# A change to a kernel

A Trainium2 kernel in raw Bass. Each change is traced through the code before it is run; then its result is given, and at the end why.

## The inputs

From the reference program:

~~~python
D_MODEL = 1024
BATCH = 1
SEQ = 128
DEPTH = 1
DEC_BATCH = 1
DEC_SEQ = 1024
PAST_LEN = 128
GRID_W = 64
CHUNK = 128
EPS = 1e-6
SSD_HEADS = 8
SSD_HEADDIM = 64
SSD_WIDTH = SSD_HEADS * SSD_HEADDIM
SSD_GROUPS = 2
SSD_STATE = 128
SSD_CONV = 5
XBC_DIM = SSD_WIDTH + 2 * SSD_GROUPS * SSD_STATE
RET_HEADS = 8
RET_KDIM = 64
RET_VDIM = 64
RET_QK_WIDTH = RET_HEADS * RET_KDIM
RET_V_WIDTH = RET_HEADS * RET_VDIM
ROPE_BASE = 10000.0
MIX_WIDTH = SSD_WIDTH + RET_V_WIDTH
PROJ_WIDTH = SSD_WIDTH + XBC_DIM + 2 * SSD_HEADS + 2 * RET_QK_WIDTH + 2 * RET_V_WIDTH
PEER_HEADS = 8
PEER_NKEYS = 128
PEER_EXPERTS = PEER_NKEYS * PEER_NKEYS
PEER_QDIM = 256
PEER_HALF = PEER_QDIM // 2
PEER_TOPK = 16
PEER_BLOCK = 128
kernel_name = 'hybrid_ssd_retention_peer_diffusion_step'
~~~

The reference program's inputs, by name, type and shape:

~~~text
x_prompt: float32 [1, 128, 1024]
x_sample: float32 [1, 1024, 1024]
state_ssd_fwd: float32 [1, 1, 8, 64, 128]
state_ssd_bwd: float32 [1, 1, 8, 64, 128]
state_ret_fwd: float32 [1, 1, 8, 64, 64]
state_ret_bwd: float32 [1, 1, 8, 64, 64]
c: float32 [1, 1024]
c_ctx: float32 [1024]
w_mod: float32 [1, 1024, 6144]
b_mod: float32 [1, 6144]
ln1_w: float32 [1, 1024]
w_in: float32 [1, 1024, 3600]
conv_w: float32 [1, 5, 1024]
conv_b: float32 [1, 1024]
dt_bias_f: float32 [1, 8]
dt_bias_b: float32 [1, 8]
a_log_f: float32 [1, 8]
a_log_b: float32 [1, 8]
d_skip: float32 [1, 8]
ssm_norm_w: float32 [1, 512]
ret_logit_f: float32 [1, 8]
ret_logit_b: float32 [1, 8]
ret_gn_w: float32 [1, 512]
ret_gn_b: float32 [1, 512]
w_out: float32 [1, 1024, 1024]
ln2_w: float32 [1, 1024]
peer_wq: float32 [1, 1024, 2048]
peer_keys: float32 [1, 8, 2, 128, 128]
peer_u: float32 [1, 16384, 1024]
peer_v: float32 [1, 16384, 1024]
lnf_w: float32 [1024]
~~~

## The kernel

This version passes the check below. Parts that the changes do not touch are left out, as marked.

~~~python
from contextlib import ExitStack
import numpy as np
import concourse.bass as bass
from concourse import mybir
F32 = mybir.dt.float32
F32R = mybir.dt.float32r
U32 = mybir.dt.uint32
ALU = mybir.AluOpType
ACT = mybir.ActivationFunctionType
AXX = mybir.AxisListType.X
UPTO = 99
P = 128
D = 1024
KD = D // P
# ... lines 15 to 17 left out
DENSE = NT - GT
TE = DENSE * P
HEADS = 8
# ... lines 21 to 28 left out
NKEY = 128
TOPK = 16
NSEL = HEADS * TOPK
NEG = -1e30
LOW = -3.0e38
class Chain:
    def __init__(self, eng, sem):
        self.eng, self.sem, self.base, self.n, self.per = eng, sem, 0, 0, None
    def step(self, n):
# ... lines 38 to 40 left out
        if self.per is None:
# ... lines 42 to 226 left out
def project_in(nc, g):
# ... lines 228 to 233 left out
    with ExitStack() as ctx:
# ... lines 235 to 428 left out
        def _(dve):
            dve.sem_inc(pre_free, 2)
            dve.sem_inc(acc_free, 2)
            def rest_x(n, s):
                dve.wait_ge(wx_hi_ready, n + 1)
                dve.tensor_tensor(wx_lo[s][:], wx[s][:], f(wx_hi[s][:]), ALU.subtract).then_inc(wx_lo_ready, 1)
            def rest_t(j):
                dve.wait_ge(wt_hi_ready, j + 1)
                dve.tensor_tensor(wt_lo[j % 2][:], wt[j % 2][:], f(wt_hi[j % 2][:]), ALU.subtract).then_inc(wt_lo_ready, 1)
            for q in range(T // TG):
                cols = slice(q * TG, (q + 1) * TG)
                dve.wait_ge(h_hi_ready, q + 1)
                dve.tensor_tensor(g.hT_lo[:, :, cols], g.hT[:, :, cols], f(h_hi[:, :, cols]), ALU.subtract).then_inc(h_lo_ready, 1)
# ... lines 442 to 465 left out
            dve.tensor_tensor(wd_lo[:], wd[:], f(wd_hi[:]), ALU.subtract).then_inc(wd_lo_ready, 1)
# ... lines 467 to 489 left out
def decay_terms(nc, g):
    with ExitStack() as ctx:
# ... lines 492 to 533 left out
        def _(dve):
# ... lines 535 to 543 left out
            own.link(dve.tensor_scalar(c[:], w[:], 1.0, None, ALU.subtract))
# ... lines 545 to 561 left out
            own.link(dve.tensor_tensor(c[:], g.ps[2][:, 0:16 * NR].rearrange("p (r c) -> p r c", r=NR), cum[:], ALU.subtract))
# ... lines 563 to 594 left out
def backward_states(nc, g):
    with ExitStack() as ctx:
# ... lines 597 to 661 left out
        def _(dve):
# ... lines 663 to 665 left out
            def step(n, s, t, a, b):
# ... lines 667 to 677 left out
                own.link(dve.tensor_tensor(v4(out, 0), v4(rp[:], 0), v4(rt[:], 0), ALU.subtract))
# ... lines 679 to 717 left out
def forward_scan(nc, g):
    with ExitStack() as ctx:
# ... lines 720 to 839 left out
        def _(dve):
# ... lines 841 to 850 left out
            def step(n, s, seq, b):
# ... lines 852 to 892 left out
                link(dve.tensor_tensor(h8(r[:]), h8(r[:]), heads_bcast(mean[:]), ALU.subtract))
# ... lines 894 to 910 left out
                link(dve.tensor_tensor(r[:], r[:], gb[:], ALU.add))
                link(dve.tensor_tensor(ycat[:, W_:], r[:], gate[:, 1, :], ALU.mult))
                dve.sem_inc(ycat_ready, 1)
            def mix(n, s):
                dve.wait_ge(out_done, n + 1)
                gain = lambda q: g1[:, bass.ds((n + 7) // 8, 1), q * 512:(q + 1) * 512].rearrange("p o (k c) -> p (o k) c", c=P)
                for q in range(2):
                    dve.tensor_tensor(gained[:, 4 * q:4 * q + 4, :], g.ps[6 + q][:].rearrange("p (k c) -> p k c", c=P), gain(q), ALU.mult).then_inc(mixchain, 1)
                dve.wait_ge(mixchain, n * 3 + 2)
                dve.tensor_tensor(xt[s][:].rearrange("p (k c) -> p k c", c=P), xt[s][:].rearrange("p (k c) -> p k c", c=P), gained, ALU.add).then_inc(mixchain, 1)
                dve.wait_ge(mixchain, n * 3 + 3)
                dve.sem_inc(mixed, 1)
            steps(dve, step)
            mix(NT - 1, 0)
        @block.tensor
        def _(pe):
            pe.wait_ge(small, 7 * 16)
            def step(n, s, seq, b):
                first = isinstance(n, int)
                pe.wait_ge(loaded[s], (n // 2) * 80 + 80)
                if not first:
                    pe.wait_ge(state_ready, n)
                qk = W_ + 2 * P
                for gr in range(2):
                    mm = pe.matmul(g.ps[4][:, gr * P:(gr + 1) * P], bc[s][:, gr, :], bc[s][:, 2 + gr, :], start=True, stop=True)
                mm.then_inc(st_done, 1)
                for c in range(16):
                    mm = pe.transpose(g.ps[c // 4][0:HD, (c % 4) * P:(c % 4 + 1) * P], rec[s][:, qk + c * HD:qk + (c + 1) * HD], g.ident[:])
                mm.then_inc(qkT_done, 1)
                for q in range(4):
                    if q == 3:
                        pe.wait_ge(qkT_ready, n * 4 + 4)
                    segment(pe, g, q, g.ps[(5, 6, 7, 0)[q]], n).then_inc(seg_done, 1)
                for h in range(HEADS):
                    mm = pe.matmul(g.ps[1 + h // 4][:, (h % 4) * P:(h % 4 + 1) * P], qkT[:, 8 + h, :], qkT[:, h, :], start=True, stop=True)
                mm.then_inc(sr_done, 1)
                pe.wait_ge(dec_ready, n * 4 + 1)
                if not first:
                    project(n - 1)
                if not first:
                    pe.wait_ge(out_stored, 64)
                pe.wait_ge(zeroed, 1)
                for gr in range(2):
                    c = bc[s][:, 2 + gr, :]
                    cols = slice(gr * 256, (gr + 1) * 256)
                    pe.matmul(g.ps[3][:, cols], c, sf[:, cols], start=True, stop=True)
                    pe.matmul(g.ps[5][:, cols], c, g.SB[:, bass.ds(b, 1), cols].rearrange("p o c -> p (o c)"), start=True, stop=True)
                pe.wait_ge(M_ready, n + 1)
                if not first:
                    pe.wait_ge(mixed, n + 2)
                for h in range(HEADS):
                    cols = slice(h * HD, (h + 1) * HD)
                    mm = pe.matmul(g.ps[6][:, cols], M[:, h, :], rec[s][:, cols], start=True, stop=True)
                mm.then_inc(ssd_done, 1)
                pe.wait_ge(weighed, n * 3 + 3)
                for h in range(HEADS):
                    pe.matmul(g.ps[(7, 0)[h // 4]][:, (h % 4) * P:(h % 4 + 1) * P], qkT[:, h, :],
                              sr[:, h].rearrange("p f d -> p (f d)"), start=True, stop=True)
                pe.wait_ge(Mr_ready, n + 1)
                for h in range(HEADS):
                    cols = slice(h * HD, (h + 1) * HD)
                    mm = pe.matmul(g.ps[4][:, cols], Mr[:, h, :], zvg[s][:, W_ + h * HD:W_ + (h + 1) * HD], start=True, stop=True)
                mm.then_inc(ret_done, 1)
                for gr in range(2):
                    cols = slice(gr * 256, (gr + 1) * 256)
                    pe.matmul(g.ps[1][:, cols], rec[s][:, W_ + gr * P:W_ + (gr + 1) * P], xw[:, cols], start=True, stop=True)
                for h in range(HEADS):
                    cols = slice(h * HD, (h + 1) * HD)
                    k = rec[s][:, qk + W_ + h * HD:qk + W_ + (h + 1) * HD]
                    mm = pe.matmul(g.ps[2][0:HD, cols], k, vw[:, cols], start=True, stop=True)
                mm.then_inc(new_states, 1)
            def project(n):
                pe.wait_ge(ycat_ready, n + 1)
                for k in range(KD):
                    mm = pe.transpose(g.ps[(3, 5)[k // 4]][:, (k % 4) * P:(k % 4 + 1) * P], ycat[:, k * P:(k + 1) * P], g.ident[:])
                mm.then_inc(yT_done, 1)
                pe.wait_ge(yT_ready, n + 1)
                for q in range(2):
                    for k in range(KD):
                        mm = pe.matmul(g.ps[6 + q][:], yT[:, k, :], wo[:, k, q * 512:(q + 1) * 512], start=(k == 0), stop=(k == KD - 1))
# ... lines 991 to 997 stand in the diff
            z = dve.max(best_of(i)[:, 8 * r:8 * r + 8], values(i))
        link(z)
        dve.memset(pad[:], 0.0)
        for i in range(lists):
            z = dve.max_index(place_of(i)[:, 8 * r:8 * r + 8], best_of(i)[:, 8 * r:8 * r + 8], values(i))
        link(z)
        if r == 0:
            dve.memset(pad[:], 0.0)
# ... lines 1006 to 1011 stand in the diff
    f = lambda ap: ap.bitcast(F32)
    with ExitStack() as ctx:
        sb = lambda n, s, d=F32: ctx.enter_context(nc.sbuf_tensor(n, s, d))
        sems = []
        sem = lambda n: new_sem(nc, ctx, f"sl_{n}", sems)
        hg_hi, hg_lo = sb("hg_hi", [P, KD, GT * P], F32R), sb("hg_lo", [P, KD, GT * P], F32R)
        w, w_lo = zip(*(twin(nc, ctx, f"wq{i}", [P, KD, P]) for i in range(2)))
        w_hi = [sb(f"wq_hi{i}", [P, KD, P], F32R) for i in range(2)]
        pad = sb("slpad", [P, 1])
        qT = [g.big[:, 4608 + i * T:4608 + (i + 1) * T] for i in range(2)]
        sc = [g.big[:, 4608 + (2 + i) * T:4608 + (3 + i) * T] for i in range(2)]
        keys = g.big[:, 4608 + 4 * T:4608 + 4 * T + NL * NKEY].rearrange("p (h c) -> p h c", h=NL)
        keys_in, w_loaded = sem("keys"), [sem("w0"), sem("w1")]
        h_hi_ready, h_lo_ready, w_hi_ready, w_lo_ready = sem("hhi"), sem("hlo"), sem("whi"), sem("wlo")
        q_done, q_copied, s_done, s_copied, searched = sem("q"), sem("qc"), sem("s"), sem("sc"), sem("searched")
        turned, rows_copied, chain = sem("turned"), sem("rows"), sem("chain")
        ctx.callback(clear_sems, nc, sems)
        block = ctx.enter_context(nc.Block())
        halves = lambda j: (g.hT[:, j, 0:GT * P], g.hT[:, j, GT * P:T])
        @block.sync
        def _(sp):
            for j in range(2):
                sp.dma_start(w[j][:], g.wq_blocks[j]).then_inc(w_loaded[j], 16)
            sp.dma_start(keys, g.keys_T).then_inc(keys_in, 16)
            for j in range(2, NL):
                sp.wait_ge(q_done, 3 * (j - 1))
                sp.dma_start(w[j % 2][:], g.wq_blocks[j]).then_inc(w_loaded[j % 2], 16)
        @block.scalar
        def _(act):
            def split_w(j):
                act.wait_ge(w_loaded[j % 2], 16 * (j // 2 + 1))
                act.activation(w_hi[j % 2][:], w[j % 2][:], ACT.Copy).then_inc(w_hi_ready, 1)
            def copy_scores(j):
                for m in range(3):
                    act.wait_ge(s_done, 3 * j + m + 1)
                    if m == 0 and j >= 2:
                        act.wait_ge(searched, j - 1)
                    act.activation(sc[j % 2][:, m * 3 * P:(m + 1) * 3 * P], g.ps[6 + (3 * j + m) % 2][:, 0:3 * P], ACT.Copy).then_inc(s_copied, 1)
            split_w(0)
            for k in range(KD):
                few, many = halves(k)
                act.activation(hg_hi[:, k, :], few, ACT.Copy)
                act.activation(g.h_hi[:, k, :], many, ACT.Copy).then_inc(h_hi_ready, 1)
            split_w(1)
            for j in range(NL):
                for c, (a, b) in enumerate(CH):
                    act.wait_ge(q_done, 3 * j + c + 1)
                    if c == 0 and j >= 2:
                        act.wait_ge(s_done, 3 * (j - 1))
                    act.activation(qT[j % 2][:, a:b], g.ps[3 * (j % 2) + c][:, 0:b - a], ACT.Copy).then_inc(q_copied, 1)
                if j >= 1:
                    copy_scores(j - 1)
                if j + 2 < NL:
                    split_w(j + 2)
            copy_scores(NL - 1)
            for q in range(GT):
                for i in range(2):
                    act.wait_ge(turned, 2 * q + i + 1)
                    act.activation(g.hrow[:, q, i * 512:(i + 1) * 512], g.ps[2 * q + i][:], ACT.Copy).then_inc(rows_copied, 1)
        @block.gpsimd
        def _(pool):
            for j in range(NL):
                pool.wait_ge(w_hi_ready, j + 1)
                pool.tensor_tensor(w_lo[j % 2][:], w[j % 2][:], f(w_hi[j % 2][:]), ALU.subtract).then_inc(w_lo_ready, 1)
        @block.vector
        def _(dve):
            own = Chain(dve, chain)
            for k in range(KD):
                few, many = halves(k)
                dve.wait_ge(h_hi_ready, k + 1)
                dve.tensor_tensor(hg_lo[:, k, :], few, f(hg_hi[:, k, :]), ALU.subtract)
                dve.tensor_tensor(g.h_lo[:, k, :], many, f(g.h_hi[:, k, :]), ALU.subtract).then_inc(h_lo_ready, 1)
            for j in range(NL):
                dve.wait_ge(s_copied, 3 * j + 3)
                top_rounds(dve, own.link, pad, lambda t: sc[j % 2][:, t * P:(t + 1) * P], lambda t: g.best[:, t, j, :],
                           lambda t: g.place[:, t, j * TOPK:(j + 1) * TOPK], NT)
                dve.sem_inc(searched, 1)
        @block.tensor
        def _(pe):
            def query(j):
# ... lines 1092 to 1126 left out
NE = NKEY
H1, BODY = 48, 8
H2 = H1 + DENSE * BODY
# ... lines 1130 to 1139 left out
def hidden_and_gates(nc, g):
# ... lines 1141 to 1143 left out
    with ExitStack() as ctx:
# ... lines 1145 to 1149 left out
        uw, u_hi, u_lo = pair("uw", [P, KD, P]), pair("u_hi", [P, KD, P], F32R), pair("u_lo", [P, KD, P], F32R)
        so = pair("so", [P, HALF])
        sel3, iota, pad = sb("sel3", [P, 3, TE]), sb("iota", [P, P]), sb("hgpad", [P, 1])
        cand = g.big[:, 4608:6656].rearrange("p (h a b) -> p h a b", h=HEADS, a=TOPK)
        hit = g.big[:, 6656:8704].rearrange("p (s a) -> p s a", a=TOPK)
        placef = g.big[:, 8704:8960].rearrange("p (h s k) -> p h s k", s=2, k=TOPK)
# ... lines 1156 to 1158 left out
        pos = g.big[:, 9600:9728].bitcast(U32)
# ... lines 1160 to 1167 left out
        u_hi_ready, u_lo_ready, s_done, act_done = sem("uhi"), sem("ulo"), sem("s"), sem("act")
# ... lines 1169 to 1172 left out
        i16 = iota[:, 0:TOPK].unsqueeze(1).broadcast_to([P, NSEL, TOPK])
        spread = lambda s: placef[:, :, s, :].unsqueeze(2).broadcast_to([P, HEADS, TOPK, TOPK])
# ... lines 1175 to 1177 left out
        def _(sp):
            sp.dma_start(uw[0][:], g.u_T[0]).then_inc(u_loaded[0], 16)
            sp.dma_start(uw[1][:], g.u_T[1]).then_inc(u_loaded[1], 16)
            sp.dma_start(iota[:], g.iota_d).then_inc(small, 16)
            sp.sem_inc(so_stored[0], 16)
            sp.sem_inc(so_stored[1], 16)
            def store(e, b):
                sp.wait_ge(act_done, e * 2 + b + 1)
                sp.dma_start(g.s_d[bass.ds(e, 1), :, b * HALF:(b + 1) * HALF].rearrange("o p t -> p (o t)"), so[b][:]).then_inc(so_stored[b], 16)
            def load(e, s):
                sp.wait_ge(u_lo_ready, e - 1)
                sp.dma_start(uw[s][:], g.u_T[bass.ds(e, 1)].rearrange("o p k c -> p (o k) c")).then_inc(u_loaded[s], 16)
            load(2, 0)
            load(3, 1)
            with sp.Fori(0, NE // 2 - 2) as j:
                for s in range(2):
                    for b in range(2):
                        store(j * 2 + s, b)
                    load(j * 2 + (s + 4), s)
            for e in range(NE - 4, NE):
                for b in range(2):
                    store(e, b)
            for b in range(2):
                sp.wait_ge(so_stored[b], 16 * (NE + 1))
        @block.scalar
        def _(act):
            def split_u(e, s, j):
                act.wait_ge(u_loaded[s], j * 16 + 16)
                act.activation(u_hi[s][:], uw[s][:], ACT.Copy).then_inc(u_hi_ready, 1)
            def gelu(e, s):
                for b in range(2):
                    act.wait_ge(s_done, e * 2 + b + 1)
                    act.wait_ge(so_stored[b], e * 16 + 16)
                    act.activation(so[b][:], g.ps[4 + 2 * s + b][:, 0:HALF], ACT.Gelu_apprx_tanh).then_inc(act_done, 1)
            def plain(e, s, j):
                gelu(e, s)
                split_u(e + 2, s, j + 1)
            split_u(0, 0, 0)
            split_u(1, 1, 0)
            act.sem_inc(copied, 2 * R)
            act.sem_inc(g_stored, 16)
            plain(0, 0, 0)
            plain(1, 1, 0)
            with act.Fori(1, H1 // 2 - 1) as j:
                plain(j * 2, 0, j)
                plain(j * 2 + 1, 1, j)
            act.wait_ge(top_ready, 1)
            act.activation(topv, topv, ACT.Exp).then_inc(exp_done, 1)
            plain(H1 - 2, 0, H1 // 2 - 1)
            plain(H1 - 1, 1, H1 // 2 - 1)
            for d in range(DENSE):
                act.wait_ge(turned, d + 1)
                act.activation(sel3[:, :, d * P:(d + 1) * P], g.ps[d % 4][:, 0:3 * P].rearrange("p (c t) -> p c t", c=3),
                               ACT.Copy).then_inc(sel_copied, 1)
            def evacuate(d, i, q):
                r = d * PER + 4 * i + q
                if i == 0 and q == 0:
                    act.wait_ge(g_stored, d * 16 + 16)
                for b in range(2):
                    act.wait_ge(prod, r * 2 + b + 1)
                    t = (4 * i + q) * G + b * (G // 2)
                    act.activation(out[:, :, t:t + G // 2].rearrange("p c t -> p t c"),
                                   g.ps[2 * (q % 2) + b][:].rearrange("p (t c) -> p t c", c=P), ACT.Copy).then_inc(copied, 1)
            with act.Fori(0, DENSE) as d:
                for k in range(BODY):
                    e, s = d * BODY + (H1 + k), k % 2
                    j = d * (BODY // 2) + (H1 + k) // 2
                    if k < 4:
                        for q in range(4):
                            evacuate(d, k, q)
                    plain(e, s, j)
                    if k == 3:
                        act.wait_ge(copied, d * (2 * PER) + 2 * PER + 2 * R)
                        act.dma_start(g.gates_d.rearrange("b a t -> a b t")[:, :, bass.ds(d * P, P)], out).then_inc(g_stored, 16)
            plain(H2, 0, H2 // 2)
            plain(H2 + 1, 1, H2 // 2)
            act.wait_ge(dots_done, GT * NSEL)
            act.activation(g.dots, g.dots, ACT.Gelu_apprx_tanh).then_inc(gelu_done, 1)
            with act.Fori(H2 // 2 + 1, NE // 2 - 1) as j:
                plain(j * 2, 0, j)
                plain(j * 2 + 1, 1, j)
            gelu(NE - 2, 0)
            gelu(NE - 1, 1)
            act.wait_ge(g_stored, 16 * (DENSE + 1))
        @block.gpsimd
# ... lines 1263 to 1273 stand in the diff
                if e < H1:
                    turn = slots_between(U1, 8, H1 - 3, e)
                else:
                    turn = range(min(u_slot(e), GT * NSEL), min(u_slot(e + 1), GT * NSEL))
                for n in turn:
                    if n >= NU:
                        pool.wait_ge(dots_done, n - NU + 1)
                    gather(n, g.u_rows, n // NSEL, n % NSEL)
                if e == H2 + 3:
                    pool.wait_ge(dots_done, GT * NSEL)
                for n in slots_between(V1, H2 + 3, NE - 1, e):
# ... lines 1285 to 1296 stand in the diff
                z.then_inc(dots_done, 1)
            def dots(n, many):
                for i in range(n, min(n + many, GT * NSEL)):
                    dot(i)
                return n + many
            def choose(t, n, many):
                dve.tensor_copy(placef.rearrange("p h s k -> p (h s) k"), g.place[:, t])
# ... lines 1304 to 1312 stand in the diff
                link(dve.tensor_scalar(ab[:, 1], pos, 15, None, ALU.bitwise_and))
                link(dve.tensor_copy(abf, ab))
                h4 = hit.rearrange("p (h k) a -> p h k a", h=HEADS)
                for s in range(2):
# ... lines 1317 to 1325 stand in the diff
                if t == GT - 1:
                    for q in range(GT):
                        link(dve.tensor_scalar(first[:, q], idx[:, q, 0], float(NKEY), None, ALU.mult))
                        link(dve.tensor_tensor(g.pick[q], first[:, q], idx[:, q, 1], ALU.add))
# ... lines 1330 to 1335 stand in the diff
            link(dve.reciprocal(den, den))
            link(dve.tensor_tensor(every, every, den.unsqueeze(2).broadcast_to([P, NT * HEADS, TOPK]), ALU.mult))
            for q in range(GT):
                z = dve.tensor_copy(g.gate01[q], topv[:, q])
            link(z)
            dve.sem_inc(sel_ready, 1)
            dve.wait_ge(sel_copied, DENSE)
            numbers = iota[:].unsqueeze(1).broadcast_to([P, G, P])
            def group(r):
                s = r % R
                if r >= R:
                    dve.wait_ge(prod, 2 * (r - R) + 2)
                for q in range(G):
                    t = r * G + q
                    dve.tensor_scalar(one[s][:, q], iota[:], sel3[:, 0, t:t + 1], sel3[:, 2, t:t + 1], ALU.is_equal, ALU.mult)
                dve.tensor_tensor(two[s], numbers, sel3[:, 1, r * G:(r + 1) * G].unsqueeze(2).broadcast_to([P, G, P]),
                                  ALU.is_equal).then_inc(pair_ready, 1)
            for d in range(DENSE):
                for k in range(BODY):
# ... lines 1355 to 1365 stand in the diff
                    z = dve.tensor_scalar(g.hrow[:, q], rows[n % NU], g.coef[:, q, i:i + 1], None, ALU.mult)
                else:
                    dve.wait_ge(added, n - 1)
                    z = dve.scalar_tensor_tensor(g.hrow[:, q], rows[n % NU], g.coef[:, q, i:i + 1], g.hrow[:, q], ALU.mult, ALU.add)
                z.then_inc(added, 1)
        @block.tensor
        def _(pe):
            def half(e, s, b, first=False):
                if b == 0:
                    pe.wait_ge(u_lo_ready, e + 1)
                if not first:
                    pe.wait_ge(act_done, e * 2 + (b - 3))
                for k in range(KD):
                    for i, (u, h) in enumerate(((u_hi, g.h_hi), (u_hi, g.h_lo), (u_lo, g.h_hi))):
                        mm = pe.matmul(g.ps[4 + 2 * s + b][:, 0:HALF], u[s][:, k, :], h[:, k, b * HALF:(b + 1) * HALF],
                                       start=(k == 0 and i == 0), stop=(k == KD - 1 and i == 2))
                mm.then_inc(s_done, 1)
            def hidden(e, s, first=False):
                half(e, s, 0, first)
                half(e, s, 1, first)
            def product(d, i, q):
                r = d * PER + 4 * i + q
                pe.wait_ge(pair_ready, r + 1)
                for b in range(2):
                    pe.wait_ge(copied, r * 2 + b + 1)
                    for c in range(G // 2):
                        mm = pe.matmul(g.ps[2 * (q % 2) + b][:, c * P:(c + 1) * P], one[q % R][:, b * (G // 2) + c], two[q % R][:, b * (G // 2) + c],
                                       start=True, stop=True)
                    mm.then_inc(prod, 1)
            hidden(0, 0, True)
            hidden(1, 1, True)
            with pe.Fori(1, H1 // 2) as j:
                hidden(j * 2, 0)
                hidden(j * 2 + 1, 1)
            pe.wait_ge(sel_ready, 1)
            for d in range(DENSE):
                if d >= 4:
                    pe.wait_ge(sel_copied, d - 3)
                for c, x in enumerate((idx[:, GT + d, 0], idx[:, GT + d, 1], topv[:, GT + d])):
                    mm = pe.transpose(g.ps[d % 4][:, c * P:(c + 1) * P], x, g.ident[:])
                mm.then_inc(turned, 1)
            pe.wait_ge(sel_copied, DENSE)
            with pe.Fori(0, DENSE) as d:
                for k in range(BODY):
                    e, s = d * BODY + (H1 + k), k % 2
                    for b in range(2):
                        if k < 4:
                            product(d, k, 2 * b)
                            product(d, k, 2 * b + 1)
                        half(e, s, b)
            with pe.Fori(H2 // 2, NE // 2) as j:
                hidden(j * 2, 0)
                hidden(j * 2 + 1, 1)
VA, VB = 104, GT * NSEL - V1 - 104
def outputs(nc, g):
    RING, TA, TB = 4, 4, DENSE - 4
    N = 2 * NE
    f = lambda ap: ap.bitcast(F32)
    with ExitStack() as ctx:
        sb = lambda n, s, d=F32: ctx.enter_context(nc.sbuf_tensor(n, s, d))
        sems = []
        sem = lambda n: new_sem(nc, ctx, f"ou_{n}", sems)
        psem = lambda n, k=RING: [sem(f"{n}{i}") for i in range(k)]
        vw, v_lo = zip(*(twin(nc, ctx, f"vw{i}", [P, D]) for i in range(RING)))
        a, a_lo = zip(*(twin(nc, ctx, f"ga{i}", [P, TA * P]) for i in range(RING)))
        v_hi, a_hi = ([sb(f"{n}{i}", [P, w], F32R) for i in range(RING)] for n, w in (("v_hi", D), ("a_hi", TA * P)))
        gt = [sb(f"gt{i}", [P, TA * P]) for i in range(RING)]
        ya, x = sb("ya", [P, TA, D]), sb("fnx", [P, NT, D])
        g2, lnf, junk, ss = sb("g2", [P, 2, D]), sb("lnfw", [P, D]), sb("fnjunk", [P, D]), sb("fnss", [P, NT])
        rows = [g.hT[:, 4 + i, 0:D] for i in range(NU)]
        v_loaded, a_loaded, row_loaded = psem("vl"), psem("al"), psem("row", NU)
        v_hi_ready, v_lo_ready, a_ready, a_hi_ready, a_lo_ready, o_done = (
            sem(n) for n in ("vhi", "vlo", "a", "ahi", "alo", "o"))
        added, ya_done, small, ms_ready, root_done, chain, fin, stored = (
            sem(n) for n in ("added", "ya", "small", "ms", "root", "chain", "fin", "st"))
        ctx.callback(clear_sems, nc, sems)
        block = ctx.enter_context(nc.Block())
        span = lambda p: (0, TA * P) if p == 0 else (TA * P, TE)
        @block.sync
        def _(sp):
            def loads(p, e, j):
                c0, c1 = span(p)
                for s in range(RING):
                    sp.wait_ge(o_done, p * NE + e + (s + 1))
# ... lines 1450 to 1453 left out
            for p in range(2):
                with sp.Fori(0, NE // RING) as j:
# ... lines 1456 to 1462 left out
        def _(act):
            def ready(p, e, j, which):
                c0, c1 = span(p)
                for s in which:
                    act.wait_ge(v_loaded[s], j * 16 + (p * NE // RING + 1) * 16)
                    act.activation(v_hi[s][:], vw[s][:], ACT.Copy).then_inc(v_hi_ready, 1)
                    act.wait_ge(a_ready, p * NE + e + (s + 1))
                    act.activation(a_hi[s][:, 0:c1 - c0], a[s][:, 0:c1 - c0], ACT.Copy).then_inc(a_hi_ready, 1)
            with act.Fori(0, NE // RING // 2) as j:
# ... lines 1472 to 1475 left out
            with act.Fori(NE // RING // 2, NE // RING) as j:
                ready(0, j * RING, j, range(RING))
            ready(1, 0, 0, range(RING - 1))
            act.wait_ge(o_done, RING + NE)
# ... lines 1480 to 1482 left out
            with act.Fori(1, NE // RING - 2) as j:
# ... lines 1484 to 1486 left out
            with act.Fori(NE // RING - 2, NE // RING) as j:
# ... lines 1488 to 1498 left out
        def _(dve):
# ... lines 1500 to 1507 left out
            def gated(p, e):
                c0, c1 = span(p)
                n, s = p * NE + e, e % RING
# ... lines 1511 to 1513 left out
                dve.tensor_tensor(v_lo[s][:], vw[s][:], f(v_hi[s][:]), ALU.subtract).then_inc(v_lo_ready, 1)
                dve.wait_ge(a_hi_ready, n + 1)
                dve.tensor_tensor(a_lo[s][:, 0:c1 - c0], a[s][:, 0:c1 - c0], f(a_hi[s][:, 0:c1 - c0]), ALU.subtract).then_inc(a_lo_ready, 1)
# ... lines 1517 to 1523 left out
            for e in range(NE):
                gated(0, e)
                for n in slots_between(VA, 0, NE, e):
                    add_row(n)
            dve.wait_ge(small, 64)
            for e in range(NE):
# ... lines 1530 to 1563 left out
        def _(pe):
            pe.sem_inc(o_done, RING)
            def products(p, e, first=False, last=False):
                for s in range(RING):
                    pe.wait_ge(v_lo_ready, p * NE + e + (s + 1))
                    pe.wait_ge(a_lo_ready, p * NE + e + (s + 1))
# ... lines 1570 to 1579 left out
            for p in range(2):
                products(p, 0, True)
                with pe.Fori(1, NE // RING - 1) as j:
                    products(p, j * RING)
                products(p, NE - RING, last=True)
# ... lines 1585 to 1620 left out
def rope_tables():
# ... lines 1622 to 1626 left out
    for half, pos in enumerate((t // 64, t % 64)):
        ang = (pos.astype(np.float32)[:, None] * inv[None, :]).astype(np.float32)
# ... lines 1629 to 1696 left out
~~~

## The check

Each version is built for the chip and then run in the instruction-level simulator with its race detector on. The run must end, and the outputs must be finite and agree with the reference within bounds. A version can fail by a data race, a semaphore race, a deadlock, NaN or inf, wrong values, a read of memory that it has not written, or a refusal by the build. The simulator fills memory that was never written with NaN and refuses most reads of bytes that still belong to an earlier tile. The race detector takes semaphore waits and drains, with what follows from them, as order. Queue order serves between TensorE's matmuls and transposes, except in the row-tile case below; on another engine it does not order a compute instruction's write after an earlier compute instruction's read, whatever the distance. It also counts as data races, when nothing orders them, two engines on one PSUM bank and 32-partition quadrant, reads included; two matmuls from different row tiles of one tiling mode into one bank and quadrant; and two Pool instructions in which different Q7 cores both read or both write the same 16 partitions, the cores being counted from each operand's start partition. A wait on an engine's compute instruction covers its earlier compute instructions. Most reads of SBUF or PSUM bytes last written under another tensor's name are refused, padding included.

## Change 1, to the kernel above

~~~diff
--- before.py
+++ after.py
@@ -991,7 +991,7 @@
                 mm.then_inc(out_done, 1)
             steps(pe, step)
             project(NT - 1)
-def top_rounds(dve, link, pad, values, best_of, place_of, lists):
+def top_rounds(dve, link, pad, values, best_of, place_of, lists, between=None):
     for r in range(2):
         dve.memset(pad[:], 0.0)
         for i in range(lists):
@@ -1006,6 +1006,8 @@
             for i in range(lists):
                 z = dve.match_replace(values(i), best_of(i)[:, 0:8], values(i), LOW)
             link(z)
+            if between is not None:
+                between()
 NL = 2 * HEADS
 def score_lists(nc, g):
     CH = ((0, GT * P), (GT * P, GT * P + TE // 2), (GT * P + TE // 2, T))
@@ -1263,11 +1265,6 @@
         def _(pool):
             def gather(n, table, q, i):
                 pool.indirect_dma_start(rows[n % NU], None, table, bass.IndirectOffsetOnAxis(ap=g.pick[q][:, i:i + 1], axis=0)).then_inc(row_loaded[n % NU], 16)
-            def low(e):
-                pool.wait_ge(u_hi_ready, e + 1)
-                pool.tensor_tensor(u_lo[e % 2][:], uw[e % 2][:], f(u_hi[e % 2][:]), ALU.subtract).then_inc(u_lo_ready, 1)
-            low(0)
-            low(1)
             for e in range(NE):
                 if e == 8:
                     pool.wait_ge(picked, 1)
@@ -1285,12 +1282,15 @@
                     if n >= NU:
                         pool.wait_ge(added, n - NU + 1)
                     gather(n, g.v_rows, n % 2, n // 2)
-                if e + 2 < NE:
-                    low(e + 2)
         @block.vector
         def _(dve):
             own = Chain(dve, chain)
             link = own.link
+            blocks = iter(range(NE))
+            def low():
+                e = next(blocks)
+                dve.wait_ge(u_hi_ready, e + 1)
+                dve.tensor_tensor(u_lo[e % 2][:], uw[e % 2][:], f(u_hi[e % 2][:]), ALU.subtract).then_inc(u_lo_ready, 1)
             def dot(n):
                 dve.wait_ge(row_loaded[n % NU], 16 * (n // NU + 1))
                 z = dve.tensor_tensor_reduce(rows[n % NU], rows[n % NU], g.hrow[:, n // NSEL], 1.0, 0.0, ALU.mult, ALU.add, g.dots[:, n // NSEL, n % NSEL:n % NSEL + 1])
@@ -1304,9 +1304,11 @@
                 b4 = g.best[:, t].rearrange("p (h s) k -> p h s k", s=2)
                 link(dve.tensor_tensor(cand, b4[:, :, 0, :].unsqueeze(3).broadcast_to([P, HEADS, TOPK, TOPK]),
                                        b4[:, :, 1, :].unsqueeze(2).broadcast_to([P, HEADS, TOPK, TOPK]), ALU.add))
+                low()
                 n = dots(n, many // 4)
                 top_rounds(dve, link, pad, lambda i: cand[:, i].rearrange("p a b -> p (a b)"), lambda i: top[:, i, :],
-                           lambda i: pos[:, i * TOPK:(i + 1) * TOPK], HEADS)
+                           lambda i: pos[:, i * TOPK:(i + 1) * TOPK], HEADS, low)
+                low()
                 n = dots(n, many - 3 * (many // 4))
                 dve.tensor_tensor(topv[:, t].rearrange("p (h k) -> p h k", h=HEADS), top, top[:, :, 0:1].broadcast_to([P, HEADS, TOPK]), ALU.subtract)
                 dve.tensor_scalar(ab[:, 0], pos, 4, None, ALU.logical_shift_right)
@@ -1317,9 +1319,12 @@
                     link(dve.tensor_tensor(hit, abf[:, s].unsqueeze(2).broadcast_to([P, NSEL, TOPK]), i16, ALU.is_equal))
                     link(dve.tensor_tensor(h4, h4, spread(s), ALU.mult))
                     link(dve.tensor_reduce(idx[:, t, s], hit, AXX, ALU.add))
+                    low()
                     n = dots(n, many // 4)
                 return n
             dve.wait_ge(small, 16)
+            low()
+            low()
             n = 0
             for t in range(NT):
                 n = choose(t, n, 0 if t < GT else (9 if t < 6 else 8))
@@ -1330,6 +1335,7 @@
                     dve.sem_inc(picked, 1)
             assert n == U1
             dve.sem_inc(top_ready, 1)
+            low()
             dve.wait_ge(exp_done, 1)
             every = topv.rearrange("p t k -> p (t k)").rearrange("p (l k) -> p l k", k=TOPK)
             link(dve.tensor_reduce(den, every, AXX, ALU.add))
@@ -1355,11 +1361,16 @@
                     if k < 4:
                         for q in range(4):
                             group(d * PER + 4 * k + q)
+                    low()
                     n = dots(n, 3 if k < 4 else 4)
+            low()
+            low()
             dve.wait_ge(gelu_done, 1)
             for q in range(GT):
                 link(dve.tensor_tensor(g.coef[:, q], g.dots[:, q], g.gate01[q], ALU.mult))
             for n in range(V1):
+                if n % 3 == 0 and H2 + 2 + n // 3 < NE:
+                    low()
                 q, i, m = n % 2, n // 2, GT * NSEL + n
                 dve.wait_ge(row_loaded[n % NU], 16 * (m // NU + 1))
                 if n < GT:
~~~

### Trace

1. Hunks in order.
- `top_rounds` gains a parameter `between=None`.
- A call `between()` follows `link(z)` after the `match_replace` loop. It touches no buffer itself.
- Pool loses `low(0)`, `low(1)` and its definition, which wrote `u_lo[e % 2]`, read `uw` and `u_hi`, waited on `u_hi_ready` and incremented `u_lo_ready`.
- Pool loses `low(e + 2)`. Only gathers and their waits remain.
- Vector gains `blocks = iter(range(NE))` and a `low()` with the same instruction and semaphores.
- `choose` gains `low()` after `cand`, through `between`, after `top_rounds`, and once per `s`.
- Two `low()` calls come before the `choose` loop, and one after `top_ready`.
- One `low()` per `(d, k)` comes before `dots`, two after that loop, and a guarded one in the V1 loop.

2. Sizes. `copy_scores` copies three pieces of `3 * P` per list, so T = 9·128 and NT = 9. `gather(n, g.v_rows, n % 2, n // 2)` fits GT = 2, so DENSE = 7 and H2 = 48 + 56 = 104. The dots agree: 4·9 + 3·8 = 60 in `choose`, plus 7·(4·3 + 4·4) = 196, makes 256 = GT·NSEL. Within one `choose` with many = 9 the calls give 2 + 3 + 2 + 2 = 9.

3. Does the iterator hand out 128 blocks exactly? `between()` stands at the indent of `link(z)` under `if r == 0:`, so it runs once per `top_rounds`. Each `choose` therefore makes 1 + 1 + 1 + 2 = 5 calls. Sum: 2 + 45 = 47, plus one after `top_ready` = 48 = H1. The dense loop adds 56, giving 104 = H2, and the next two give 106. The last loop's test `H2 + 2 + n // 3 < NE` admits n = 0, 3, ..., 63, which is 22 calls, for a total of 128. This needs V1 ≥ 64. V1 is set in a left-out line; `VB = GT * NSEL - V1 - 104` only bounds it by 152. The guard would have no use at V1 ≤ 66, so it fits a larger V1. The printed lines show no shortfall.

4. Operands and names. `dve.tensor_tensor(u_lo[e % 2][:], uw[e % 2][:], f(u_hi[e % 2][:]), ALU.subtract)` has SBUF operands `[P, KD, P]`, all starting at partition 0, so the two-quadrant hazard in the Trainium skill's VectorE page does not arise. `wd_lo` has the same form on Vector. `uw` is filled by DMA and `u_hi` by ACT before `u_hi_ready`. `f` was already used in this function by the removed Pool code. Nothing reads bytes unwritten or under another name.

5. Buffer reuse. Could `low(e)` overwrite `u_lo` while TensorE still reads block e-2? It waits `u_hi_ready, e + 1`; that increment is `split_u(e)`, which ACT issues in `plain(e-2)` after `gelu(e-2)` waited for both halves in `s_done`. TensorE in turn waited `u_lo_ready` at e-1, so the earlier Vector write of that slot is ordered too, without leaning on queue order. Could ACT overwrite `u_hi` while `low(e)` reads it? `split_u(e + 2)` follows `s_done` of block e, which follows `u_lo_ready` e+1. Could the DMA overwrite `uw`? `load(e)` waits `u_lo_ready, e - 1`, which is the completion of `low(e-2)`; that follows ACT's read of the same slot. All three are closed.

6. `u_lo_ready` now has increments only from Vector, in block order, and `u_hi_ready` still only from ACT. No wait can be met by a different mixture of increments.

7. First trips, the new cycle risk. Vector is now a link in TensorE's chain. `low(0)` and `low(1)` need `split_u(0)` and `split_u(1)`, issued first on ACT. `low(2)` in `choose(0)` needs `plain(0)`: TensorE's block 0 needs `u_lo_ready` 1, already given, and `so_stored` starts at 16. SP issues both stores of block 0 and then `load(4, 0)`, which waits `u_lo_ready` 3, that is `low(2)`; `load(2, 0)` came earlier. In `choose`, `low(e)` always needs only blocks through e-2.

8. The end of the first phase. Does ACT's `top_ready` wait close a cycle? ACT's loop `Fori(1, H1 // 2 - 1)` ends with `plain(45)`, which issues split 47. The last `low` of `choose(8)` is block 46, needing `plain(44)`. Vector then increments `top_ready` before `low(47)`, whose split precedes ACT's wait. `gelu(45)` needs store 44, which SP issues after `load(47)`, needing `low(45)`. These exist. After Exp, `plain(46)` and `plain(47)` need blocks 46 and 47; Vector has issued both lows before `exp_done`. ACT then reaches `sel_copied`, TensorE reaches `sel_ready`, and Vector continues.

9. The dense loop, d = 0, k = 0. Product r waits `copied` at 2r + b + 1 with a head start of 2R, and uses two bank pairs, consistent with R = 2. Vector issues groups 0 to 3 and then `low(48)`, while TensorE issues products 0 and 1 and then `half(48, s, 0)`, which waits `u_lo_ready` 49. Group 2 needs `prod` 2 and group 3 needs `prod` 4, both from products before that half. Vector therefore reaches `low(48)`; split 48 was in `plain(46)`. Had group 3 needed product 2, this would have hung.

10. k = 2. Group 8 needs product 6, after `half(49, s, 0)`, whose `low(49)` is already issued. Groups 10 and 11 need products 8 and 9, which stand before `half(50, s, 0)`. Those products need evacuations 6 and 7, which ACT makes in k = 1 after `plain(48)`. Then `low(50)` needs split 50 from `plain(48)`, done. For k ≥ 4 there are no groups. At the next d, group 16 needs product 14, in k = 3 after `half` b = 0 of a block whose low came earlier. The pattern holds.

11. Gathers and `dots`. Pool's waits that remain are `picked`, `dots_done` and `added`. Losing the wait on `u_hi_ready` only lets gathers issue sooner. A gather into `rows[n % NU]` still waits `dots_done, n - NU + 1`, and V gathers wait for all 256 dots, so each slot still has one transfer in flight. Vector's `low()` calls stand apart from the gathers and add no wait on Pool.

12. The tail. `low(104)` and `low(105)` need `plain(102)` and `plain(103)`, both in ACT's dense loop. Vector then waits `gelu_done`; ACT must first run `plain(104)` and `plain(105)`, needing those two lows and splits 106 and 107. SP's `load(107)` waits `u_lo_ready` 106, which `low(105)` gives. All 256 dots precede this wait. At n = 0 `low(106)` and at n = 3 `low(107)` find their splits; at n = 6 `low(108)` needs `plain(106)`, hence `low(106)`. The last, n = 63, is `low(127)`. V rows depend on the 256 dots and on `added`, so no cycle appears.

13. Vector neighbours. `low()` after `link` precedes `memset(pad[:], 0.0)` or a `dot`; its bytes are disjoint from `cand`, `hit`, `pad` and `hrow`. It uses none of `chain`, so the counts held by `link` are unchanged.

14. Weighing. Counts meet H1, H2 and NE exactly, and the waits run without a cycle at each phase change. The riskiest new access is Vector's write of `u_lo` ahead of TensorE's `half`, closed by `dve.wait_ge(u_hi_ready, e + 1)` for overwriting, and by the groups preceding `low()` needing only products issued before that half. The unseen V1 leaves a small risk of a hang. The forecast is a pass.

Verdict before the run: it passes the check (chance of passing: 90 in 100).

### Result

The version passed the check. It also gave the right result on a Trainium2 chip.

## Why change 1 passed

A near version deadlocked:

~~~text
DeadlockException: Deadlock detected!
simulate(): machine quiescent with 7 timeline(s) still parked — deadlock:
  Core 0: PE waits for DVE, DVE waits for ACT, ACT waits for PE.
  The program has branches, so an instruction said to be still to come may never run.
  Core 0: PE is stuck at I-17936 (FusedRegOps, just before kernel.py:1390): hg_ulo (Sem105) is 105 and must be >= 106. DVE I-12351 (TensorTensor, kernel.py:1293) would add 1, but comes 3 instructions after I-12346, where DVE is stuck; 21 more instructions would add to it.
[cut]
~~~

From that version to this one:

~~~diff
--- before.py
+++ after.py
@@ -1365,4 +1365,5 @@
                     n = dots(n, 3 if k < 4 else 4)
             low()
+            low()
             dve.wait_ge(gelu_done, 1)
             for q in range(GT):
~~~

Once the subtraction sits on Vector, Vector both feeds TensorE's hidden blocks and waits for ACT's late GELU. The deciding place here is `dve.wait_ge(gelu_done, 1)`. ACT issues that GELU only after `plain(H2, 0, H2 // 2)` and `plain(H2 + 1, 1, H2 // 2)`, which wait in `gelu` on `s_done` for blocks 104 and 105. TensorE computes them only after `pe.wait_ge(u_lo_ready, e + 1)`, at 105 and 106. Vector must therefore issue `low()` 106 times first: 2 + 45 + 1 + 56 = 104, and the two calls after the dense loop bring it to 106.

The near version had one call there. Its message shows the result: `hg_ulo` "is 105 and must be >= 106", so block 105 is missing, and PE waits for DVE, DVE for ACT, ACT for PE. DVE is likely parked on `gelu_done`, though the message does not name that semaphore. The absent increment was to come from the first `low()` of the V1 loop, behind that wait.

The rule comes from the code: an engine that waits for a result must already have issued what the result depends on. Before the change Pool did this subtraction and had no `gelu_done` wait.

The trace in hindsight. Step 12 decided it: "Vector then waits `gelu_done`; ACT must first run `plain(104)` and `plain(105)`, needing those two lows". That is the cycle the near version ran into. Step 13 is false in "`low()` after `link` precedes `memset(pad[:], 0.0)` or a `dot`": for t < GT `many` is 0, so the call after `top_rounds` precedes the `topv` `tensor_tensor`; the bytes are still disjoint from those of `low()`. The other counts recompute: 47, 48, 104, 106, 128. Step 3 rested on the left-out V1. The near version's message settles it: one instruction plus "21 more" is 22 calls in the V1 loop, so V1 is at least 64.

To carry over. When a producer's work moves to an engine that also waits on a downstream result, count the producer calls issued before each such wait against the largest count the result needs.
